# Hybrid transformer: softmax attention, recurrences, state-space scan, sigmoid attention and MLP

A Trainium2 kernel in Tile, and a series of changes to it. Each change is traced through the code, then its result is given.

The kernel keeps a 1024 × 1024 activation transposed in `XH` and `XL`, a high and a low `F32R` part, and `mm3` forms each product from three matmuls. `run` opens four phases, each with its own SBUF and PSUM pools, in which tags such as "P" (4 KiB per partition) and "H" (2 KiB) share a fixed number of slots. Weights stream through the three-slot tags "wr", "wh" and "wl" of `wp`: a sync-queue DMA loads them, the scalar engine rounds them and GpSimd subtracts to get the low part. Results too large to stay on chip go to DRAM tiles such as `qd`, `yd` and `x1p` and are loaded again later. Tile derives all waits from the tile accesses and gives a slot to a tile at its first write.

## The inputs

The reference program's inputs, by name, type and shape:

~~~text
x: float32 [1, 1024, 1024]
positions: int32 [1, 1024]
ab_w_in: float32 [1, 1024, 1952]
ab_conv_w: float32 [1, 4, 512]
ab_conv_b: float32 [1, 512]
ab_gate_a_w: float32 [1, 8, 64, 64]
ab_gate_a_b: float32 [1, 512]
ab_gate_x_w: float32 [1, 8, 64, 64]
ab_gate_x_b: float32 [1, 512]
ab_lambda: float32 [1, 512]
mla_q_norm: float32 [1, 256]
mla_kv_norm: float32 [1, 128]
mla_w_uq: float32 [1, 256, 768]
mla_w_ukv: float32 [1, 128, 1024]
ab_w_out: float32 [1, 1024, 1024]
ab_ln_g: float32 [1, 1024]
ab_ln_b: float32 [1, 1024]
ssd_w_in: float32 [1, 1024, 5152]
ssd_conv_w: float32 [1, 4, 3072]
ssd_conv_b: float32 [1, 3072]
ssd_dt_bias: float32 [1, 32]
ssd_a_log: float32 [1, 32]
ssd_d: float32 [1, 32]
ssd_norm: float32 [1, 2048]
ssd_w_out: float32 [1, 2048, 1024]
ssd_ln_g: float32 [1, 1024]
ssd_ln_b: float32 [1, 1024]
p_2: float32 [1, 1, 1024, 256]
g_mix_2: float32 [1, 1024]
w_in_2: float32 [1, 1024, 3072]
conv_w_2: float32 [1, 3, 512]
g_conv_out_2: float32 [1, 512]
g_attn_out_2: float32 [1, 512]
w_out_2: float32 [1, 1024, 1024]
g_mlp_2: float32 [1, 1024]
w_up_2: float32 [1, 1024, 4096]
w_down_2: float32 [1, 4096, 1024]
g_ple_2: float32 [1, 1024]
w_ple_gate_2: float32 [1, 1024, 1024]
w_ple_proj_2: float32 [1, 256, 1024]
g_final_2: float32 [1024]
~~~

## The kernel

This version passes the check below. Parts that the changes do not touch are left out, as marked.

~~~python
import math
from contextlib import ExitStack, contextmanager
import concourse.bass as bass
import concourse.tile as tile
from concourse import mybir
from concourse._compat import with_exitstack
F32 = mybir.dt.float32
F32R = mybir.dt.float32r
I32 = mybir.dt.int32
AF = mybir.ActivationFunctionType
A = mybir.AluOpType
AX = mybir.AxisListType
PSUM = bass.MemoryType.PSUM
T = 1024
D = 1024
HN = 512
NEG = -1.0e30
MARKS = []
OPT = dict(c1=1, DA=3, DC=3, NA=26, XA=3, PA=8, HA=32, EA=3,  NB=23, HB=3, EB=4, SA='g', SC='g', FB=4, NP=11, NH=34, EC=0, TA=3, TC=3)
ALPHA = 2.0 ** 0.5
MLA_SCALE = 96.0 ** -0.5
SB_SCALE = 64.0 ** -0.5
INV_FREQ = [
    1.0, 0.5623413324356079, 0.3162277638912201, 0.17782793939113617,
    0.10000000149011612, 0.05623412877321243, 0.0316227748990059, 0.017782794311642647,
# ... lines 26 to 28 left out
VEC = {}
_VN = [("conv_w", 16), ("conv_b", 4), ("ga_b", 4), ("gx_b", 4), ("lam", 4), ("qn", 2), ("kvn", 1),
# ... lines 31 to 37 left out
NVEC = _o
class K:
    def __init__(self, ctx, tc, d, taps, stop):
# ... lines 41 to 44 left out
        self.cp = ctx.enter_context(tc.tile_pool(name="cp", bufs=1))
        self.wp = ctx.enter_context(tc.tile_pool(name="wp", bufs=3))
        self.dp = ctx.enter_context(tc.tile_pool(name="dp", bufs=1, space=bass.MemoryType.DRAM))
        cp = self.cp
        self.vec = cp.tile([128, NVEC], F32, name="vec")
        self.XH = [cp.tile([128, T], F32R, name=f"XH{k}") for k in range(8)]
        self.XL = [cp.tile([128, T], F32R, name=f"XL{k}") for k in range(8)]
        self.uid = 0
    @contextmanager
    def phase(self, ns, nh, nd=0, ne=0, nt=2, npv=0, tmp_p=False):
        self.ns, self.nh, self.nd, self.ne = ns, nh, nd, ne
        self.nt, self.npv, self.tmp_p = nt, npv, tmp_p
        with ExitStack() as c:
            pool = lambda nm, **kw: c.enter_context(self.tc.tile_pool(name=self.nm(nm), bufs=1, reuse_waits="tile", **kw))
            self.ph = pool("ph")
            self.ap = pool("ap")
            self.pp = pool("pp", space=PSUM)
            yield
    def v(self, name, i=0, n=1):
        o, _ = VEC[name]
        return self.vec[:, o + i:o + i + n]
    def mark(self, s):
        MARKS.append((s, self.uid))
    def nm(self, s):
        self.uid += 1
        return f"{s}_{self.uid}"
    def tap(self, name, ap):
        if name in self.taps:
            self.nc.sync.dma_start(self.taps[name], ap)
    def P(self, nm, w=T):
        return self.ap.tile([128, w], F32, tag="P", bufs=self.ns, name=self.nm(nm))
    def D(self, nm):
        return self.ap.tile([128, T], F32, tag="D", bufs=self.nd, name=self.nm(nm))
    def E(self, nm):
        if not self.ne:
            return self.h(nm)
        return self.ap.tile([128, HN], F32, tag="E", bufs=self.ne, name=self.nm(nm))
    def R(self, nm):
        return self.ap.tile([128, T], F32R, tag="P", bufs=self.ns, name=self.nm(nm))
    def g(self):
        return self.pp.tile([128, T], F32, tag="g", bufs=2, name=self.nm("g"))
    def t1(self):
        return self.pp.tile([128, HN], F32, tag="t", bufs=self.nt, name=self.nm("t"))
    def u1(self):
        return self.pp.tile([128, HN], F32, tag="u", bufs=4 - self.nt - self.npv, name=self.nm("u"))
    @staticmethod
    def hs(t):
        return [t[:, 0:HN], t[:, HN:T]]
    def prs(self, hi, lo):
        return self.hs(hi), self.hs(lo)
    def pair(self, nm, sb):
        w0 = (2 * sb + 1) * 128
        if sb < 2:
            t = self.P(nm)
            return t[:, 0:w0], t[:, w0:2 * w0 + 128]
        return self.P(nm)[:, 0:w0], self.P(nm)[:, 0:w0 + 128]
    def spsum(self, how, W):
        if W <= HN and how != "g":
            return self.t1() if how == "t" else self.u1()
        return self.g()
    def X(self):
        return [self.prs(hi, lo) for hi, lo in zip(self.XH, self.XL)]
    def weights(self, ap, kt):
        nc = self.nc
        out = []
        for c in range(0, kt, 4):
            n = min(4, kt - c) * 128
            raw = self.wp.tile([128, HN], F32, tag="wr", bufs=3, name=self.nm("wr"))
            hi = self.wp.tile([128, HN], F32R, tag="wh", bufs=3, name=self.nm("wh"))
            lo = self.wp.tile([128, HN], F32R, tag="wl", bufs=3, name=self.nm("wl"))
            nc.sync.dma_start(raw[:, :n], ap[:, c * 128:c * 128 + n])
            nc.scalar.copy(hi[:, :n], raw[:, :n])
            nc.gpsimd.tensor_tensor(lo[:, :n], raw[:, :n], hi[:, :n].bitcast(F32), op=A.subtract)
            for j in range(n // 128):
                out.append((hi[:, j * 128:j * 128 + 128], lo[:, j * 128:j * 128 + 128]))
        return out
    def mm3(self, ps, w, a, start, stop):
        nc = self.nc
        nc.tensor.matmul(ps, w[0], a[0], start=start, stop=False)
        nc.tensor.matmul(ps, w[0], a[1], start=False, stop=False)
        nc.tensor.matmul(ps, w[1], a[0], start=False, stop=stop)
    def gemm(self, ps, w, act, n):
        kt = len(w)
        for k in range(kt):
            self.mm3(ps, w[k], (act[k][0][n], act[k][1][n]), k == 0, k == kt - 1)
    def gemm_full(self, ap, act, kt=None):
        w = self.weights(ap, kt or len(act))
        ps = self.g()
        self.gemm2(ps, w, act)
        return ps
    def halves(self, ws, act):
        out = [self.P("hv") for w in ws]
        for n in range(2):
            for o, w in zip(out, ws):
                ps = self.t1()
                self.gemm(ps, self.weights(w, len(act)), act, n)
                self.nc.scalar.copy(o[:, n * HN:n * HN + HN], ps)
        return out
    def gemm2(self, ps, w, act):
        kt = len(w)
        for k in range(kt):
            for n in range(2):
                s = slice(n * HN, n * HN + HN)
                self.mm3(ps[:, s], w[k], (act[k][0][n], act[k][1][n]), k == 0, k == kt - 1)
    def lo(self, eng, out, src, hi):
        eng.tensor_tensor(out, src, hi.bitcast(F32), op=A.subtract)
    def consts(self):
        nc, cp, d = self.nc, self.cp, self.d
        self.ident = cp.tile([128, 128], F32, name="ident")
        nc.sync.dma_start(self.ident, d["ident"])
        self.ident_r = cp.tile([128, 128], F32R, name="ident_r")
        nc.vector.tensor_copy(self.ident_r, self.ident)
        self.ones = cp.tile([128, 128], F32, name="ones")
        nc.vector.memset(self.ones, 1.0)
    def rstd_from(self, out, ps, scale, eps, times=1.0):
        nc, n = self.nc, out.shape[0]
        nc.scalar.preload_act_table_set("natural_log_exp_and_others")
        nc.scalar.activation(out, ps, AF.Ln, scale=scale, bias=self.eps_ap(eps)[:n])
        nc.scalar.activation(out, out, AF.Exp, scale=-0.5, bias=self.eps_ap(math.log(times))[:n] if times != 1.0 else 0.0)
    def eps_ap(self, eps):
        if not hasattr(self, "_eps"):
            self._eps = {}
        if eps not in self._eps:
            t = self.cp.tile([128, 1], F32, name=self.nm("eps"))
            self.nc.vector.memset(t, eps)
            self._eps[eps] = t
        return self._eps[eps]
    def rope_tables(self):
        nc = self.nc
        R = slice(64, 128)
        pi = self.ap.tile([128, T], I32, tag="D", bufs=self.nd, name="pos_i")
        nc.sync.dma_start(pi[R, :], self.d["pos"].partition_broadcast(64))
        fc = self.ph.tile([128, 2], F32, name="fc")
        nc.sync.dma_start(fc, self.d["fcol"])
        ang = self.P("ang")
        nc.vector.tensor_copy(ang[R], pi[R])
        nc.vector.tensor_scalar(ang[R], ang[R], fc[R, 0:1], None, op0=A.mult)
        kk = self.P("kk")
        nc.vector.tensor_scalar(kk[R], ang[R], 0.15915494309189535, 12582912.0, op0=A.mult, op1=A.add)
        nc.vector.tensor_scalar(kk[R], kk[R], -12582912.0, None, op0=A.add)
        c1 = 6.28125
        r1 = 2 * math.pi - c1
        c2 = math.floor(r1 * 2 ** 17) / 2 ** 17
        c3 = r1 - c2
        for c in (c1, c2, c3):
            nc.vector.scalar_tensor_tensor(ang[R], kk[R], -c, ang[R], op0=A.mult, op1=A.add)
        nc.vector.tensor_scalar(ang[R], ang[R], math.pi - 1e-6, -math.pi + 1e-6, op0=A.min, op1=A.max)
        cs = self.cs = self.P("cs")
        nc.vector.scalar_tensor_tensor(ang[64:96], ang[64:96], -1.0, ang[64:96], op0=A.mult, op1=A.max)
        hp = self.ph.tile([128, 1], F32, name="hp")
        nc.vector.memset(hp, math.pi / 2)
        nc.scalar.activation(cs[64:96], ang[64:96], AF.Sin, scale=-1.0, bias=hp[64:96])
        nc.scalar.activation(cs[96:128], ang[96:128], AF.Sin, scale=fc[96:128, 1:2])
    def start(self, wi):
        nc, P, R = self.nc, self.P, self.R
        ps = [self.hs(self.g()), self.hs(self.g()), [self.t1(), self.t1()], [self.u1(), self.u1()]]
        w = [(R("wh"), R("wl")) for m in range(4)]
        def wload(m, c):
            s = slice(c * HN, c * HN + HN)
            raw = self.wp.tile([128, HN], F32, tag="wr", bufs=3, name=self.nm("wr"))
            hi, lo = (x[:, s] for x in w[m])
            nc.sync.dma_start(raw, wi[m][:, s])
            nc.scalar.copy(hi, raw)
            self.lo(nc.gpsimd, lo, raw, hi)
        def xload(k):
            raw = self.D("xr")
            nc.sync.dma_start(raw, self.d["xT"][k * 128:k * 128 + 128, :])
            nc.scalar.copy(self.XH[k], raw)
            self.lo(nc.vector, self.XL[k], raw, self.XH[k])
        wload(0, 0)
        xload(0)
        for m in range(1, 4):
            wload(m, 0)
        for k in range(1, 4):
            xload(k)
        for m in range(4):
            wload(m, 1)
        for k in range(4, 8):
            xload(k)
        X = self.X()
        for k in range(8):
            c = slice(k * 128, k * 128 + 128)
            for m in range(4):
                for n in range(2):
                    self.mm3(ps[m][n], (w[m][0][:, c], w[m][1][:, c]), (X[k][0][n], X[k][1][n]), k == 0, k == 7)
        return ps
    def phase_a(self):
        nc, v, P, R, d = self.nc, self.v, self.P, self.R, self.d
        wi = d["wa_in"]
        ps = self.start(wi)
        X = self.X()
# ... lines 236 to 240 left out
        RQ, RKV = P("RQ"), P("RKV")
        def evac(src, outs, gname):
            acc = None
            for i, p in enumerate(src):
                hi, lo = outs[i]
                sq = P("sq")
                for n in range(2):
# ... lines 248 to 250 left out
                    nc.scalar.activation(sq[:, s], p[n], AF.Square)
                if acc is not None:
                    nc.vector.tensor_tensor(sq, sq, acc, op=A.add)
                acc = sq
            return acc
        def norm(acc, rst, inv_n, times=1.0):
            for n in range(2):
                s = slice(n * HN, n * HN + HN)
                ps = self.t1()
                nc.tensor.matmul(ps, self.ones, acc[:, s], start=True, stop=True)
                self.rstd_from(rst[:, s], ps, inv_n, 1e-6, times)
        sq, skv = evac(ps[:2], cq, "qn"), evac(ps[2:3], [ckv], "kvn")
# ... lines 263 to 271 left out
        self.krd = [self.dp.tile([32, T], F32, name=f"kr{y}d") for y in "hl"]
# ... lines 273 to 286 left out
        self.qd = [self.dp.tile([1024, T], F32, name=f"q{y}d") for y in "hl"]
        self.kd = [self.dp.tile([512, T], F32, name=f"k{y}d") for y in "hl"]
        def spill(ps, f, dst, k):
            x, hi, lo = P("x"), R("hi"), R("lo")
            nc.vector.tensor_tensor(x, ps, f, op=A.mult)
            nc.scalar.copy(hi, x)
            self.lo(nc.vector if k % 2 else nc.gpsimd, lo, x, hi)
            for a, b in zip(dst, (hi, lo)):
                nc.sync.dma_start(a[k * 128:k * 128 + 128, :], b.bitcast(F32))
# ... lines 296 to 306 left out
        self.ya = self.dp.tile([512, T], F32, name="ya")
        self.gd = self.dp.tile([512, T], F32, name="gd")
        for i in [4, 5, 6, 7, 0, 1, 2, 3]:
# ... lines 310 to 315 left out
            if i < 4:
                y = ys[i]
                nc.vector.scalar_tensor_tensor(y, y, 0.5, tg, op0=A.mult, op1=A.mult)
                nc.sync.dma_start(self.ya[i * 128:i * 128 + 128, :], y)
            else:
                nc.sync.dma_start(self.gd[i * 128 - 512:i * 128 - 384, :], tg)
        self.transposed_v(vf, self.XH)
    def rglru(self, X):
        nc, v, P, R, cp = self.nc, self.v, self.P, self.R, self.cp
        wi = self.d["wa_in"]
        hb = self.ph.tile([128, 8], F32, name="half_b")
        nc.vector.tensor_scalar(hb[:, 0:4], v("ga_b", 0, 4), 0.5, None, op0=A.mult)
        nc.vector.tensor_scalar(hb[:, 4:8], v("gx_b", 0, 4), 0.5, None, op0=A.mult)
        sp = self.ph.tile([128, 16], F32, name="sp")
        nc.vector.scalar_tensor_tensor(sp[:, 0:4], v("lam", 0, 4), -1.0, v("lam", 0, 4), op0=A.mult, op1=A.max)
        nc.scalar.activation(sp[:, 4:8], sp[:, 0:4], AF.Exp, scale=-1.0)
        nc.scalar.activation(sp[:, 8:12], sp[:, 4:8], AF.Ln, bias=1.0)
        nc.vector.tensor_scalar(sp[:, 0:4], v("lam", 0, 4), -1.0, 0.0, op0=A.mult, op1=A.max)
        nc.vector.tensor_tensor(sp[:, 0:4], sp[:, 0:4], sp[:, 8:12], op=A.add)
        nc.vector.tensor_scalar(sp[:, 4:8], sp[:, 0:4], 2.0, None, op0=A.mult)
        nc.vector.tensor_scalar(sp[:, 8:12], sp[:, 0:4], -4.0, None, op0=A.mult)
        wg = self.D("wg")
        wgh, wgl = R("wgh"), R("wgl")
        nc.sync.dma_start(wg, self.d["w_gate"])
        nc.scalar.copy(wgh, wg)
        self.lo(nc.gpsimd, wgl, wg, wgh)
        ys, st = [], {}
        def conv(i):
# ... lines 344 to 390 left out
    def av(self, h, sb, Pn, V, PT, out):
        nc = self.nc
        if sb % 2 == 0:
            self.pv = self.u1() if not self.npv else self.pp.tile([128, HN], F32, tag="pv", bufs=self.npv, name=self.nm("pv"))
        pv = self.pv[:, sb % 2 * 256:sb % 2 * 256 + 256]
        nk = 2 * sb + 2
        for k0 in range(0, nk, 2):
# ... lines 398 to 402 left out
            for j in range(2):
                for qi in range(2):
# ... lines 405 to 407 left out
                    nc.tensor.transpose(ps[:, c:c + 128], Pn[qi][:, (k0 + j) * 128:(k0 + j) * 128 + 128], self.ident)
            for x in [slice(0, 256), slice(384, 512)] if last else [slice(0, 512)]:
                y = slice(o + x.start, o + x.stop)
                nc.scalar.copy(th[:, y], ps[:, x])
                self.lo(nc.vector, tl[:, y], ps[:, x], th[:, y])
            for j in range(2):
                kt = k0 + j
                w = V[kt][:, h * 128:h * 128 + 128]
                c0 = 128 if kt == nk - 1 else 0
                s = slice(o + j * 256 + c0, o + j * 256 + 256)
                nc.tensor.matmul(pv[:, c0:256], w, th[:, s], start=kt == 0, stop=False)
                nc.tensor.matmul(pv[:, c0:256], w, tl[:, s], start=False, stop=kt == nk - 1)
        if sb % 2:
            tmp = self.ph.tile([64, HN], F32, tag="av", bufs=2, name=self.nm("avt"))
            nc.scalar.copy(tmp, self.pv[64:128])
            nc.vector.tensor_tensor(out, self.pv[0:64], tmp, op=A.add)
    def attend_a(self):
        nc, P, d = self.nc, self.P, self.d
        V = self.XH
        PT = [(self.XL[0], self.XL[1]), (self.XL[2], self.XL[3])]
        self.pt_i = 0
        m = self.E("m_raw")
        nc.sync.dma_start(m[:, :128], d["mask_le"])
        mask_le = self.ph.tile([128, 128], F32R, name="mask_le")
        nc.vector.tensor_copy(mask_le, m[:, :128])
        QH, QL = self.XL[4:6], self.XL[6:8]
        KH, KL = [[self.ph.tile([128, T], F32R, name=f"K{y}{i}") for i in range(2)] for y in "HL"]
        for b in range(2):
# ... lines 436 to 440 left out
        def load(half, h):
            b = h % 2
            q, k = slice(half * HN, half * HN + HN), slice(0, half * HN + HN)
            for x in range(2):
                nc.sync.dma_start((QH, QL)[x][b][:, q].bitcast(F32), self.qd[x][h * 128:h * 128 + 128, q])
                nc.sync.dma_start((KH, KL)[x][b][0:64, k].bitcast(F32), self.kd[x][h * 64:h * 64 + 64, k])
        def scores(h, sb):
# ... lines 448 to 450 left out
            for i, p_ in zip((2 * sb, 2 * sb + 1), out):
                W = 128 * (i + 1)
                ps = self.spsum(OPT['SA'], W)
                q = (qh[:, i * 128:i * 128 + 128], ql[:, i * 128:i * 128 + 128])
                for c in range(0, W, HN):
                    e = min(W, c + HN)
                    last = e == W
                    self.mm3(ps[:, c:e], q, (kh[:, c:e], kl[:, c:e]), True, not last)
                    if last:
                        nc.tensor.matmul(ps[:, W - 128:W], self.ident_r, mask_le, start=False, stop=True)
                s_ = self.ph.tile([128, 2], F32, tag="st", bufs=8, name=self.nm("st"))
                m, r = s_[:, 0:1], s_[:, 1:2]
                nc.vector.reduce_max(m, ps[:, :W], axis=AX.X, negate=True)
                nc.scalar.activation(p_, ps[:, :W], AF.Exp, bias=m, accum_out=r)
                nc.vector.reciprocal(r, r)
                nc.gpsimd.tensor_tensor(p_, p_, r.to_broadcast([128, W]), op=A.mult)
            st[h, sb] = out
        def finish(h, sb):
            pr, j = divmod(h, 2)
            half = sb // 2
            if (half, pr) not in y:
                y[half, pr] = self.h("y")
            self.av(h, sb, st.pop((h, sb)), V, PT, y[half, pr][64 * j:64 * j + 64])
        act = [None] * 8
        def rnn_act(n):
            for i in range(4):
                x = self.E("ya")
                nc.sync.dma_start(x, self.ya[i * 128:i * 128 + 128, n * HN:n * HN + HN])
                hi, lo = self.split_h(x)
                act[i] = ([hi] * 2, [lo] * 2)
        def attn_act(n):
            for i in range(4):
                x, g = y[n, i], self.E("gt")
                nc.sync.dma_start(g, self.gd[i * 128:i * 128 + 128, n * HN:n * HN + HN])
                nc.vector.scalar_tensor_tensor(x, x, 0.5, g, op0=A.mult, op1=A.mult)
                hi, lo = self.split_h(x)
                act[4 + i] = ([hi] * 2, [lo] * 2)
        accs = []
        def out_m(n, m):
            t[m][n] = self.h("t")
            if m == 0:
                accs.append(self.h("acc"))
            self.out_part(n, m, d["wa_out"], act, d["xT"], t, ALPHA, accs[n], ps=self.u1() if n == 0 else self.t1())
        self.attend(load, scores, finish, rnn_act, attn_act, out_m, OPT['DA'])
        self.x1d = self.dp.tile([D, T], F32, name="x1d")
        for n in range(2):
# ... lines 497 to 502 left out
                    nc.sync.dma_start(self.taps[f"x1_{m}"][:, s], t[m][n])
    def out_part(self, n, m, wd, act, res, t, alpha, acc=None, ps=None):
        nc = self.nc
        w = self.weights(wd[m], len(act))
        ps = ps or self.t1()
        self.gemm(ps, w, act, n)
        r = self.E("res") if self.ne else t[m][n]
        nc.sync.dma_start(r, res[m * 128:m * 128 + 128, n * HN:n * HN + HN])
        nc.vector.scalar_tensor_tensor(t[m][n], r, alpha, ps, op0=A.mult, op1=A.add)
        if acc is not None:
            if m == 1:
                nc.vector.tensor_tensor(acc, t[0][n], t[1][n], op=A.add)
            elif m:
                nc.vector.tensor_tensor(acc, acc, t[m][n], op=A.add)
    def h(self, nm, dt=F32):
        return self.ap.tile([128, HN], dt, tag="H", bufs=self.nh, name=self.nm(nm))
    def tmp(self, nm):
        return self.P(nm)[:, :HN] if self.tmp_p else self.h(nm)
    def layernorm(self, n, t, acc, gname, bname):
        nc, v = self.nc, self.v
        ps = self.u1()
        nc.tensor.matmul(ps, self.ones, acc, start=True, stop=True)
        a2 = self.tmp("a2")
        for m in range(8):
            nc.vector.scalar_tensor_tensor(t[m][n], ps, -1.0 / D, t[m][n], op0=A.mult, op1=A.add)
            if m == 0:
                nc.scalar.activation(a2, t[m][n], AF.Square)
            else:
                sq = self.tmp("sq")
                nc.scalar.activation(sq, t[m][n], AF.Square)
                nc.vector.tensor_tensor(a2, a2, sq, op=A.add)
        ps = self.u1()
        nc.tensor.matmul(ps, self.ones, a2, start=True, stop=True)
        self.rstd_from(a2, ps, 1.0 / D, 1e-5)
        for m in range(8):
            nc.vector.tensor_tensor(t[m][n], t[m][n], a2, op=A.mult)
            nc.scalar.activation(t[m][n], t[m][n], AF.Identity, scale=v(gname, m), bias=v(bname, m))
    def split_x(self, n, t):
        nc = self.nc
        s = slice(n * HN, n * HN + HN)
        for m in range(8):
            nc.scalar.copy(self.XH[m][:, s], t[m][n])
            self.lo(nc.vector, self.XL[m][:, s], t[m][n], self.XH[m][:, s])
    def phase_b(self):
        nc, v, P, R, cp, d = self.nc, self.v, self.P, self.R, self.cp, self.d
        X = self.X()
        wi = d["wb_in"]
        mask01 = self.ph.tile([128, 128], F32, name="mask01")
# ... lines 551 to 553 left out
        hw = self.ph.tile([128, 120], F32, name="hw")
# ... lines 555 to 558 left out
        H = slice(0, 32)
# ... lines 560 to 565 left out
        an = self.ph.tile([128, 1], F32, name="a_neg")
# ... lines 567 to 577 left out
        tm = self.ph.tile([128, 3, 256], F32, name="tm")
# ... lines 579 to 584 left out
        csd = self.dp.tile([8, 32, 128], F32, name="csd")
        ecd = self.dp.tile([8, 32, 128], F32, name="ecd")
        decd = self.dp.tile([32, 8], F32, name="decd")
# ... lines 588 to 590 left out
        ecl = self.ph.tile([32, 8], F32, name="ecl")
        nc.vector.tensor_copy(ecl, ecv[H, :, 127])
        nc.sync.dma_start(decd, ecl)
        dec = self.ph.tile([128, 32, 8], F32, name="dec")
        nc.sync.dma_start(dec, decd.partition_broadcast(128))
        self.yd = self.dp.tile([2 * D, T], F32, name="yd")
# ... lines 597 to 611 left out
        self.zd = self.dp.tile([2 * D, T], F32, name="zd")
        self.bcd = self.dp.tile([8 * 128, T], F32, name="bcd")
        def proj_bc(g, i):
            x = conv_silu(1 + 10 * g + i, 16 + 4 * i + g)
            k = 2 * g + i
            nc.sync.dma_start(self.bcd[k * 128:k * 128 + 128, :], x)
        def load_bc(g):
            for i in range(2):
                k = 2 * g + i
                x = P("bc")
                nc.sync.dma_start(x, self.bcd[k * 128:k * 128 + 128, :])
                bc.setdefault(g, []).append(x)
# ... lines 624 to 646 left out
        def proj_x(u, i):
            g, hg = divmod(u, 2)
            xs.setdefault(u, []).append(conv_silu(1 + 10 * g + 2 + 4 * hg + i, 4 * g + 2 * hg + i))
        def proj_z(u, i):
            g, hg = divmod(u, 2)
            ps = self.gemm_full(wi[1 + 10 * g + 4 + 4 * hg + i], X)
            o = P("z")
            nc.scalar.activation(o, ps, AF.Tanh, scale=0.5)
            nc.vector.scalar_tensor_tensor(o, o, 1.0, ps, op0=A.add, op1=A.mult)
            k = 2 * u + i
            nc.sync.dma_start(self.zd[k * 128:k * 128 + 128, :], o)
        hst, stg = {}, {}
        def stage1(u, cpair):
# ... lines 660 to 680 left out
            L = P("L")
# ... lines 682 to 697 left out
            for c in range(2):
# ... lines 699 to 701 left out
                if c0 + c == 7:
                    break
                self.mm3(pst[:, c * 256:c * 256 + 256], (th[:, s], tl[:, s]), (Xh[:, q], Xl[:, q]), True, True)
                hn = self.ph.tile([128, 256], F32, tag="hs", bufs=2, name=self.nm("hs"))
                q = pst[:, c * 256:c * 256 + 256]
                if c0 + c:
                    dv = dec[:, h0:h0 + 4, c0 + c][:, :, None].to_broadcast([128, 4, 64])
                    nc.vector.tensor_tensor(hn.rearrange("p (h d) -> p h d", h=4), hst[u][0].rearrange("p (h d) -> p h d", h=4), dv, op=A.mult)
                    nc.vector.tensor_tensor(hn, hn, q, op=A.add)
                else:
                    nc.vector.tensor_copy(hn, q)
                hh = self.ph.tile([128, 256], F32R, tag="hh", bufs=4, name=self.nm("hh"))
                hl = self.ph.tile([128, 256], F32R, tag="hl", bufs=4, name=self.nm("hl"))
# ... lines 715 to 718 left out
        def stage2(u, cpair):
# ... lines 720 to 727 left out
            for c in range(2):
                if prev[c]:
                    hh, hl = prev[c]
                    s = slice((c0 + c) * 128, (c0 + c) * 128 + 128)
                    for p in range(2):
                        q = slice(p * 128, p * 128 + 128)
                        self.mm3(poff[:, c * 256 + p * 128:c * 256 + p * 128 + 128], (hh[:, q], hl[:, q]), (ch[:, s], cl[:, s]), True, True)
            et = self.E("et")
            ev = et.rearrange("p (c q l) -> p c q l", c=2, q=2)
            for j in range(2):
                for p in range(2):
                    nc.sync.dma_start(ev[64 * j:64 * j + 64, :, p, :], ecd[c0:c0 + 2, h0 + 2 * p + j, :].partition_broadcast(64))
            zt = self.E("zt")
            zv = zt.rearrange("p (q x) -> p q x", q=2)
            nc.sync.dma_start(zv, self.zd[u * 256:u * 256 + 256, cols].rearrange("(q p) x -> p q x", q=2))
            if c0:
                nc.vector.tensor_tensor(et, et, poff, op=A.mult)
            else:
                nc.vector.memset(et[:, 0:256], 0.0)
                nc.vector.tensor_tensor(et[:, 256:], et[:, 256:], poff[:, 256:], op=A.mult)
            for p in range(2):
                nc.vector.scalar_tensor_tensor(ev[:, :, p, :], xt[p][:, cols].rearrange("p (c l) -> p c l", c=2), v("d_skip", 4 * g + 2 * hg + p),
                                               ev[:, :, p, :], op0=A.mult, op1=A.add)
            for c in range(2):
                pd = self.u1()
                for p in range(2):
                    q = slice(c * 256 + p * 128, c * 256 + p * 128 + 128)
                    s = slice(c * HN + p * 256, c * HN + p * 256 + 256)
                    self.mm3(pd[:, p * 256:p * 256 + 256], (Xh[:, q], Xl[:, q]), (Lh[:, s], Ll[:, s]), True, True)
                pv = pd.rearrange("p (q j l) -> p q j l", q=2, j=2)
                for j in range(2):
# ... lines 759 to 763 left out
            nc.sync.dma_start(self.yd[u * 256:u * 256 + 256, cols].rearrange("(q p) x -> p q x", q=2), zv)
            if g not in acc2:
                acc2[g] = P("acc2")
            sq = et
            nc.scalar.activation(sq, zt, AF.Square)
            if hg == 0:
                nc.gpsimd.tensor_tensor(acc2[g][:, cols], sq[:, 0:256], sq[:, 256:], op=A.add)
            else:
                for p in range(2):
                    nc.gpsimd.tensor_tensor(acc2[g][:, cols], acc2[g][:, cols], sq[:, p * 256:p * 256 + 256], op=A.add)
# ... lines 774 to 780 left out
        self.rsd = self.dp.tile([4, T], F32, name="rsd")
# ... lines 782 to 799 left out
        self.x1p = self.dp.tile([D, T], F32, name="x1p")
        act = []
        def part(m):
            t = P("t")
            nc.sync.dma_start(t, self.x1d[m * 128:m * 128 + 128, :])
            ps = self.g()
            self.gemm2(ps, self.weights(d["wb_out"][m][:, 0:1024], 8), act)
            nc.vector.scalar_tensor_tensor(t, t, ALPHA, ps, op0=A.mult, op1=A.add)
            nc.sync.dma_start(self.x1p[m * 128:m * 128 + 128, :], t)
        for c in range(4):
            fill[7, c] = [lambda m=2 * c + i: part(m) for i in range(2)]
        for j, (u, c) in enumerate(steps):
# ... lines 812 to 814 left out
            stage2(u, c)
            if not last:
                for f in fill[u, c]:
                    f()
# ... lines 819 to 829 left out
    def y_act(self, k, hi, lo):
        nc, v = self.nc, self.v
        if k % 4 == 0:
            self.rs = self.P("rs")
            nc.sync.dma_start(self.rs, self.rsd[k // 4:k // 4 + 1, :].partition_broadcast(128))
        y = self.P("yl")
        nc.sync.dma_start(y, self.yd[k * 128:k * 128 + 128, :])
        nc.vector.scalar_tensor_tensor(y, y, v("snorm", k), self.rs, op0=A.mult, op1=A.mult)
        nc.scalar.copy(hi, y)
        self.lo(nc.gpsimd, lo, y, hi)
        return self.prs(hi, lo)
    def finish_b(self):
        nc, v = self.nc, self.v
        act = [self.y_act(8 + k, self.R("yh"), self.R("yl")) for k in range(4)]
        t = [self.hs(self.P("t")) for m in range(8)]
        for n in range(2):
            s = slice(n * HN, n * HN + HN)
            r = self.E("rs")
            nc.sync.dma_start(r, self.rsd[3:4, s].partition_broadcast(128))
            for k in range(12, 16):
                y = self.E("yl")
                nc.sync.dma_start(y, self.yd[k * 128:k * 128 + 128, s])
                nc.vector.scalar_tensor_tensor(y, y, v("snorm", k), r, op0=A.mult, op1=A.mult)
                hi, lo = self.XH[k - 12][:, s], self.XL[k - 12][:, s]
                nc.scalar.copy(hi, y)
                self.lo(nc.gpsimd, lo, y, hi)
                if n == 0:
                    act.append(self.prs(self.XH[k - 12], self.XL[k - 12]))
        for n in range(2):
            s = slice(n * HN, n * HN + HN)
            acc = self.h("acc")
            for m in range(8):
                self.out_part(n, m, [self.d["wb_out"][i][:, 1024:2048] for i in range(8)], act, self.x1p, t, 1.0, acc)
            self.layernorm(n, t, acc, "ln2_g", "ln2_b")
            for m in range(8):
                nc.sync.dma_start(self.x2d[m * 128:m * 128 + 128, s], t[m][n])
                if f"x2_{m}" in self.taps:
                    nc.sync.dma_start(self.taps[f"x2_{m}"][:, s], t[m][n])
            self.rms_split(n, t, "g_mix")
# ... lines 869 to 904 left out
    def split_h(self, y):
        hi, lo = self.h("hh", F32R), self.h("hl", F32R)
        self.nc.scalar.copy(hi, y)
        self.lo(self.nc.gpsimd, lo, y, hi)
        return hi, lo
    def selectors(self):
        self.sel = self.ph.tile([128, 32], F32, name=self.nm("sel"))
        self.nc.sync.dma_start(self.sel, self.d["sel"])
        self.selT = self.ph.tile([8, 512], F32, name=self.nm("selT"))
        self.nc.sync.dma_start(self.selT, self.d["selT"])
    def project_c(self):
        nc, v, P, R, d = self.nc, self.v, self.P, self.R, self.d
        X = self.X()
        wi = d["wc_in"]
        self.selectors()
        self.cvd = self.dp.tile([512, T], F32, name="cvd")
        cc, xc = [P("cc") for i in range(4)], [P("xc") for i in range(4)]
        for n in range(2):
            s = slice(n * HN, n * HN + HN)
            for i in range(4):
                for j in range(3):
                    w = self.weights(wi[3 * i + j], 8)
                    ps = self.t1()
                    self.gemm(ps, w, X, n)
                    if j == 0:
                        nc.scalar.copy(cc[i][:, s], ps)
                    elif j == 1:
                        nc.vector.tensor_tensor(cc[i][:, s], cc[i][:, s], ps, op=A.mult)
                        nc.scalar.mul(xc[i][:, s], cc[i][:, s], v("conv2_w", 8 + i))
                        for k in range(2):
                            lo, e = max(n * HN, 2 - k), n * HN + HN
                            nc.vector.scalar_tensor_tensor(xc[i][:, lo:e], cc[i][:, lo - 2 + k:e - 2 + k], v("conv2_w", 4 * k + i), xc[i][:, lo:e], op0=A.mult, op1=A.add)
                    else:
                        nc.vector.tensor_tensor(xc[i][:, s], xc[i][:, s], ps, op=A.mult)
        cv = xc
        vf = []
        for p in range(4):
            ps = self.gemm_full(wi[12 + p], X)
            x = P("vf")
            nc.scalar.copy(x, ps)
            vf.append(x)
            if p in (1, 3):
                n = p // 2
                s = slice(n * HN, n * HN + HN)
                self.group_norm([x[:, s] for x in cv], "g_conv")
                for i in range(4):
                    nc.sync.dma_start(self.cvd[i * 128:i * 128 + 128, s], cv[i][:, s])
        self.qkd = [[self.dp.tile([512, T], F32, name=f"{x}{y}d") for y in "hl"] for x in "qk"]
        for p in range(4):
            for x in range(2):
                ps = self.gemm_full(wi[16 + 4 * x + p], X)
                hi, lo = R("qh"), R("ql")
                nc.scalar.copy(hi, ps)
                self.lo(nc.vector, lo, ps, hi)
                for dst, src in zip(self.qkd[x], (hi, lo)):
                    nc.sync.dma_start(dst[p * 128:p * 128 + 128, :], src.bitcast(F32))
        self.transposed_v(vf, self.XH)
    def attend_c(self):
        nc, v, P, R, d = self.nc, self.v, self.P, self.R, self.d
        self.selectors()
        m = self.E("m_raw")
        nc.sync.dma_start(m[:, :128], d["mask_lt"])
        mask_lt = self.ph.tile([128, 128], F32R, name="mask_lt")
        nc.vector.tensor_copy(mask_lt, m[:, :128])
        zero = self.ph.tile([128, 1], F32, name="zero")
        nc.vector.memset(zero, 0.0)
        V = self.XH
        PT = [(self.XL[0], self.XL[1]), (self.XL[2], self.XL[3])]
        self.pt_i = 0
        kl = self.ph.tile([128, T], F32R, name="kl")
# ... lines 975 to 985 left out
        def scores(h, sb):
# ... lines 987 to 989 left out
            for i, sg, kp in zip((2 * sb, 2 * sb + 1), out, self.pair("kp", sb)):
                W = 128 * (i + 1)
                ps = self.spsum(OPT['SC'], W)
                qc = slice(i * 128, i * 128 + 128)
                for c in range(0, W, HN):
                    e = min(W, c + HN)
                    last = e == W
                    nc.tensor.matmul(ps[:, c:e], qst[:, qc], khh[:, c:e], start=True, stop=False)
                    nc.tensor.matmul(ps[:, c:e], qst[a, qc], kl[a, c:e], start=False, stop=not last)
                    if last:
                        nc.tensor.matmul(ps[:, W - 128:W], self.ident_r, mask_lt, start=False, stop=True)
                nc.scalar.activation(sg, ps[:, :W], AF.Sigmoid, scale=SB_SCALE)
                if i % 2 == OPT.get("kp", 1):
                    nc.scalar.activation(kp, ps[:, :W], AF.Sigmoid, scale=-SB_SCALE)
                else:
                    nc.vector.tensor_scalar(kp, sg, -1.0, 1.0, op0=A.mult, op1=A.add)
                rv = kp[:, ::-1]
# ... lines 1007 to 1009 left out
        def finish(h, sb):
            pr, j = divmod(h, 2)
            half = sb // 2
            if (half, pr) not in y:
                y[half, pr] = self.h("y")
            self.av(h, sb, st.pop((h, sb)), V, PT, y[half, pr][64 * j:64 * j + 64])
        act = [None] * 8
        def conv_act(n):
            for i in range(4):
                x = self.E("cv")
                nc.sync.dma_start(x, self.cvd[i * 128:i * 128 + 128, n * HN:n * HN + HN])
                hi, lo = self.split_h(x)
                act[i] = ([hi] * 2, [lo] * 2)
        def attn_act(n):
            ys = [y[n, p] for p in range(4)]
            self.group_norm(ys, "g_attn")
            for i in range(4):
                hi, lo = self.split_h(ys[i])
                act[4 + i] = ([hi] * 2, [lo] * 2)
        def out_m(n, m):
            t[m][n] = self.h("t")
            self.out_part(n, m, d["wc_out"], act, self.x2d, t, 1.0, ps=self.u1() if n == 0 else self.t1())
        self.attend(load, scores, finish, conv_act, attn_act, out_m, OPT['DC'])
        for n in range(2):
            self.rms_split(n, t, "g_mlp")
# ... lines 1035 to 1060 left out
    def phase_d(self, t):
        nc, d, P = self.nc, self.d, self.P
        X = self.X()
        nch = 8
        def up(c):
            new = lambda nm: self.hs(self.R(nm)) if c % 2 else [self.h(nm, F32R), self.h(nm, F32R)]
            hid = [(new("hh"), new("hl")) for j in range(4)]
            def evac(j, halves, ps, q):
                nc.scalar.activation(q, ps, AF.Relu)
                nc.vector.scalar_tensor_tensor(q, ps, 0.0, q, op0=A.max, op1=A.mult)
                for i, n in enumerate(halves):
                    hi, lo = hid[j][0][n], hid[j][1][n]
                    nc.scalar.copy(hi, q[:, i * HN:i * HN + HN])
                    self.lo(nc.gpsimd, lo, q[:, i * HN:i * HN + HN], hi)
            if c == 0:
                for n in range(2):
                    for j in range(4):
                        w = self.weights(d["w_up"][j], 8)
                        ps = self.t1()
                        self.gemm(ps, w, X, n)
                        evac(j, [n], ps, P("q")[:, :HN])
            else:
                for j in range(4):
                    ps = self.gemm_full(d["w_up"][4 * c + j], X)
                    evac(j, [0, 1], ps, P("q"))
            return hid
        nxt = up(0)
        for c in range(nch):
            hid = nxt
            if c < nch - 1:
                nxt = up(c + 1)
                for m in range(8):
                    ps = self.gemm_full(d["w_down"][c * 8 + m], hid)
                    for n in range(2):
                        nc.vector.tensor_tensor(t[m][n], t[m][n], ps[:, n * HN:n * HN + HN], op=A.add)
            else:
                for n in range(2):
                    for m in range(8):
                        w = self.weights(d["w_down"][c * 8 + m], 4)
                        ps = self.t1()
                        self.gemm(ps, w, hid, n)
                        nc.vector.tensor_tensor(t[m][n], t[m][n], ps, op=A.add)
                    self.rms_split(n, t, "g_ple")
    def phase_e(self, t, out):
        nc, v, P, R, d = self.nc, self.v, self.P, self.R, self.d
        X = self.X()
        p = []
        for k in range(2):
            raw, hi, lo = self.D("p") if self.nd else P("p"), R("ph"), R("pl")
            nc.sync.dma_start(raw, d["pT"][k * 128:k * 128 + 128, :])
            nc.scalar.copy(hi, raw)
            self.lo(nc.gpsimd, lo, raw, hi)
            p.append(self.prs(hi, lo))
        for n in range(2):
            s = slice(n * HN, n * HN + HN)
# ... lines 1116 to 1125 left out
            r = self.rms(n, t)
            for m in range(8):
                nc.vector.tensor_tensor(t[m][n], t[m][n], r, op=A.mult)
                nc.scalar.mul(t[m][n], t[m][n], v("g_fin", m))
                nc.sync.dma_start(out[m * 128:m * 128 + 128, s], t[m][n])
    def run(self, out):
        with self.phase(OPT['NA'], 0, OPT['XA']):
            self.phase_a()
        self.mark("proj_a")
        with self.phase(OPT['PA'], OPT['HA'], 0, OPT['EA'], OPT['TA'], 0, True):
            self.attend_a()
        self.mark("out_a")
        self.x2d = self.dp.tile([D, T], F32, name="x2d")
        with self.phase(OPT['NB'], OPT['HB'], 0, OPT['EB']):
            self.phase_b()
            self.mark("ssd")
            self.finish_b()
            self.mark("out_b")
            self.project_c()
        self.mark("proj_c")
        with self.phase(OPT['NP'], OPT['NH'], 0, OPT['EC'], OPT.get('TC',2), 0, True):
            t = self.attend_c()
            self.mark("attn_c")
            self.phase_d(t)
            self.mark("mlp")
            self.phase_e(t, out)
        self.mark("ple")
def _cols(a):
    return a.reshape(-1, 128).T
def _mt(w, kt=None):
    k, m = w.shape
    return w.reshape(k // 128, 128, m // 128, 128).transpose(2, 1, 0, 3).reshape(m // 128, 128, k)
# ... lines 1158 to 1169 left out
    def gates(g):
        out = []
        for t in range(4):
            b = np.zeros((128, 128), f)
            b[:64, :64], b[64:, 64:] = g[2 * t], g[2 * t + 1]
            out.append(b)
        return out
# ... lines 1177 to 1236 left out
def tile_kernel(ctx, tc, d, out, taps=None):
    k = K(ctx, tc, d, taps or {}, None)
    k.run(out)
def kernel(**inputs):
# ... lines 1241 to 1245 left out
    d = {n: nc.dram_tensor(n, x.shape, mybir.dt.from_np(x.dtype), kind="ExternalInput").ap() for n, x in arrays.items()}
    out = nc.dram_tensor("outT", (D, T), F32, kind="ExternalOutput").ap()
# ... lines 1248 to 1252 left out
~~~

## The check

Each version is built for the chip and then run in the instruction-level simulator with its race detector on. The run must end, and the outputs must be finite and agree with the reference within bounds. A version can fail by a data race (a PSUM bank conflict among them), a semaphore race, a deadlock, NaN or inf, wrong values, a read of memory that it has not written, or a refusal by the build. The simulator fills memory that was never written with NaN and refuses most reads of bytes that still belong to an earlier tile. Tile gives a tile its slot at its first write; tiles of one tag take their slots in the order in which the code first writes them, while other ready work may be reordered; a deadlock over slots is found when the kernel is built.

## Change 1, to the kernel above

~~~diff
--- before.py
+++ after.py
@@ -198,16 +198,15 @@
     def start(self, wi):
         nc, P, R = self.nc, self.P, self.R
         ps = [self.hs(self.g()), self.hs(self.g()), [self.t1(), self.t1()], [self.u1(), self.u1()]]
-        w = [(R("wh"), R("wl")) for m in range(4)]
+        w = [(P("wr"), R("wh"), R("wl")) for m in range(4)]
         def wload(m, c):
             s = slice(c * HN, c * HN + HN)
-            raw = self.wp.tile([128, HN], F32, tag="wr", bufs=3, name=self.nm("wr"))
-            hi, lo = (x[:, s] for x in w[m])
+            raw, hi, lo = (x[:, s] for x in w[m])
             nc.sync.dma_start(raw, wi[m][:, s])
             nc.scalar.copy(hi, raw)
             self.lo(nc.gpsimd, lo, raw, hi)
         def xload(k):
-            raw = self.D("xr")
+            raw = P("xr")
             nc.sync.dma_start(raw, self.d["xT"][k * 128:k * 128 + 128, :])
             nc.scalar.copy(self.XH[k], raw)
             self.lo(nc.vector, self.XL[k], raw, self.XH[k])
@@ -226,7 +225,7 @@
             c = slice(k * 128, k * 128 + 128)
             for m in range(4):
                 for n in range(2):
-                    self.mm3(ps[m][n], (w[m][0][:, c], w[m][1][:, c]), (X[k][0][n], X[k][1][n]), k == 0, k == 7)
+                    self.mm3(ps[m][n], (w[m][1][:, c], w[m][2][:, c]), (X[k][0][n], X[k][1][n]), k == 0, k == 7)
         return ps
     def phase_a(self):
         nc, v, P, R, d = self.nc, self.v, self.P, self.R, self.d
~~~

In `start`, the raw weight and `xT` loads now go to tiles of tag "P" instead of `wp`'s "wr" and tag "D", and the matmul indices into `w` shift by one. Two things are to be checked: whether the 26 slots of tag "P" cover `wr`, `wh`, `wl`, `xr` and the later `phase_a` tiles in first-write order, and whether `mm3` still receives the `wh` and `wl` slices.

`wload(0, 0)` first writes `wr`, `wh` and `wl` of m = 0, and `xload(0)` one `xr`; the loops add three more triples and seven more `xr` tiles. That makes 12 + 8 = 20 first writes of tag "P" in `start`, which `phase_a` calls before `RQ` and its other tiles. With `NA=26`, all of `start` finds slots even if none is given back.

The last readers of `wr` are in `wload(m, 1)`, those of `xr` in `xload`, and those of `wh` and `wl` are the matmuls with k = 7. They write `XH`, `XL`, other tiles of the 20, or PSUM, so no release waits for a later "P" tile. Past `start`, `wr` and `xr` have no reader, and all 26 slots serve the later tiles, as before the change.

Each entry of `w` is now `(wr, wh, wl)`, and `raw, hi, lo` unpack in that order. `mm3` gets `(w[m][1][:, c], w[m][2][:, c])`, the two `F32R` slices. Columns of k = 0 to 3 come from `wload(m, 0)` and k = 4 to 7 from `wload(m, 1)`, all issued before the matmul loop.

Verdict: it passes the check.

Result: the version passed the check.

## Change 2, to the kernel above

~~~diff
--- before.py
+++ after.py
@@ -506,9 +506,8 @@
         w = self.weights(wd[m], len(act))
         ps = ps or self.t1()
         self.gemm(ps, w, act, n)
-        r = self.E("res") if self.ne else t[m][n]
-        nc.sync.dma_start(r, res[m * 128:m * 128 + 128, n * HN:n * HN + HN])
-        nc.vector.scalar_tensor_tensor(t[m][n], r, alpha, ps, op0=A.mult, op1=A.add)
+        nc.sync.dma_start(t[m][n], res[m * 128:m * 128 + 128, n * HN:n * HN + HN])
+        nc.vector.scalar_tensor_tensor(t[m][n], t[m][n], alpha, ps, op0=A.mult, op1=A.add)
         if acc is not None:
             if m == 1:
                 nc.vector.tensor_tensor(acc, t[0][n], t[1][n], op=A.add)
@@ -732,12 +731,12 @@
                     for p in range(2):
                         q = slice(p * 128, p * 128 + 128)
                         self.mm3(poff[:, c * 256 + p * 128:c * 256 + p * 128 + 128], (hh[:, q], hl[:, q]), (ch[:, s], cl[:, s]), True, True)
-            et = self.E("et")
+            et = self.h("et")
             ev = et.rearrange("p (c q l) -> p c q l", c=2, q=2)
             for j in range(2):
                 for p in range(2):
                     nc.sync.dma_start(ev[64 * j:64 * j + 64, :, p, :], ecd[c0:c0 + 2, h0 + 2 * p + j, :].partition_broadcast(64))
-            zt = self.E("zt")
+            zt = self.h("zt")
             zv = zt.rearrange("p (q x) -> p q x", q=2)
             nc.sync.dma_start(zv, self.zd[u * 256:u * 256 + 256, cols].rearrange("(q p) x -> p q x", q=2))
             if c0:
~~~

`out_part` now loads the residual straight into `t[m][n]` and updates it in place, and `stage2` takes `et` and `zt` from tag "H" instead of "E". Two things are to be checked: whether the three "H" slots set by `HB` cover `et` and `zt` across successive `stage2` calls, and whether `t[m][n]` holds only the residual when `scalar_tensor_tensor` reads and overwrites it.

`HB` gives the third phase three "H" slots. A `stage2` call first writes `et` by its `ecd` loads and then `zt` by the `zd` load, so it holds two. `et` becomes `sq`, whose last readers are the GpSimd adds into `acc2[g]`; `zt` is last read by the square and the `yd` store. All of these stand in the same call. The next call's `et` takes the third slot, and its `zt` takes one that the earlier pair returns, for which no later "H" tile is needed.

In `out_part` the DMA now first writes `t[m][n]`. `gemm` writes only `ps`, so no input of the sum waits behind that slot. In `finish_b`, `t[m][0]` and `t[m][1]` are disjoint halves of one "P" tile, so neither load touches the other's sum.

Tile makes `scalar_tensor_tensor` wait for the DMA, so its input is the residual alone. Input and output are the same elements in the same order. `ps` is its only PSUM tensor input, the one that the Trainium skill's page "PSUM — Partial Sum Buffer" allows.

Verdict: it passes the check.

Result: the version passed the check.

## Change 3, to the kernel above

~~~diff
--- before.py
+++ after.py
@@ -506,7 +506,7 @@
         w = self.weights(wd[m], len(act))
         ps = ps or self.t1()
         self.gemm(ps, w, act, n)
-        r = self.E("res") if self.ne else t[m][n]
+        r = self.E("res")
         nc.sync.dma_start(r, res[m * 128:m * 128 + 128, n * HN:n * HN + HN])
         nc.vector.scalar_tensor_tensor(t[m][n], r, alpha, ps, op0=A.mult, op1=A.add)
         if acc is not None:
~~~

`out_part` now always loads the residual into a tile from `self.E("res")`, also where `ne` is 0 and `t[m][n]` served before. Two things are to be checked: whether the 34 "H" slots of the last phase cover `res` beside the `t`, `y`, `hh` and `hl` tiles held in `attend_c`, and whether `res`, written before `t[m][n]`, can always be released without a circular wait.

The last phase has `EC=0`, so `self.E("res")` returns `self.h("res")`, one of 34 "H" slots. `act` is one list that `conv_act` and `attn_act` refill, so every `out_m(0, m)` reads it before the refill for n = 1, and 16 `hh` and `hl` tiles serve one n. The `y` tiles of half n are last read in `attn_act(n)`, before `out_m(n, m)`. At n = 0 there are 16 `hh` and `hl`, up to four `y` of half 1, eight `t` and one `res`: 29. At n = 1 there are 16, sixteen `t` and one `res`: 33.

Within `out_part` the DMA first writes `res`; `scalar_tensor_tensor` then reads it and first writes `t[m][n]`. `gemm`, issued before both, writes only `ps` and reads tiles that already hold slots. First writes of a tag follow code order, so the `res` of m + 1 cannot pass `t[m][n]`.

At m = 7 and n = 1, 16 + 8 + 7 + 1 = 32 slots are held. `t[7][1]` takes the 33rd, the vector operation completes, and `res` gives its slot back, so no circle forms. At n = 0 `ps` waits for the one "u" bank that `self.pv` also uses; `attend_a`, with the same `attend` and the same bank count, already first writes `t[m][n]` by `scalar_tensor_tensor` after that wait.

Verdict: it passes the check.

Result: the version passed the check.
